# Value projection regrouped into one 512-column-wide seven-product block, with its place in the step order, buffers and background work rearranged

A Trainium2 kernel in Tile, reviewed for correctness before it was run.

## The reference

~~~python
import math
import jax, jax.numpy as jnp
from jax import lax
import numpy as np
D_MODEL = 1024
BATCH = 1
SEQ = 1024
DEPTH = 1
DA_HEADS = 8
DA_HEAD_DIM = 64
DA_V_DIM = 2 * DA_HEAD_DIM
DA_QK_WIDTH = 2 * DA_HEADS * DA_HEAD_DIM
DA_WIDTH = DA_HEADS * DA_V_DIM
GLA_HEADS = 4
GLA_K_DIM = 128
GLA_V_DIM = 256
GLA_QK_WIDTH = GLA_HEADS * GLA_K_DIM
GLA_WIDTH = GLA_HEADS * GLA_V_DIM
GLA_GATE_RANK = 16
GLA_GATE_NORMALIZER = 16.0
GLA_CHUNK = 64
MIX_WIDTH = DA_WIDTH + GLA_WIDTH
Q_BLOCK = 128
NORM_EPS = 1e-6
IN_SPLITS = (DA_QK_WIDTH, DA_QK_WIDTH, DA_WIDTH, DA_WIDTH,
             GLA_QK_WIDTH, GLA_QK_WIDTH, GLA_WIDTH, GLA_WIDTH, GLA_GATE_RANK)
IN_WIDTH = sum(IN_SPLITS)
kernel_name = "hymba_diffattn_gla_sandwich"
def rms_norm(x, g):
    xf = x.astype(jnp.float32)
    y = xf * lax.rsqrt(jnp.mean(xf * xf, axis=-1, keepdims=True) + NORM_EPS)
    return (y * g.astype(jnp.float32)).astype(x.dtype)
def split_columns(z):
    parts, start = [], 0
    for w in IN_SPLITS:
        parts.append(z[..., start:start + w])
        start += w
    return parts
def diff_attention(q, k, v, lam):
    B, S = q.shape[:2]
    nb = S // Q_BLOCK
    q = q * (DA_HEAD_DIM ** -0.5)
    q_blocks = jnp.moveaxis(q.reshape(B, nb, Q_BLOCK, DA_HEADS, 2, DA_HEAD_DIM), 1, 0)
    key_pos = jnp.arange(S)
    def block(args):
        qb, bi = args
        s = jnp.einsum('bqhmd,bkhmd->bhmqk', qb, k).astype(jnp.float32)
        q_pos = bi * Q_BLOCK + jnp.arange(Q_BLOCK)
        mask = key_pos[None, :] <= q_pos[:, None]
        p = jax.nn.softmax(jnp.where(mask, s, -jnp.inf), axis=-1)
        w = p[:, :, 0] - lam * p[:, :, 1]
        return jnp.einsum('bhqk,bkhv->bqhv', w.astype(v.dtype), v)
    out = lax.map(block, (q_blocks, jnp.arange(nb)))
    return jnp.moveaxis(out, 0, 1).reshape(B, S, DA_HEADS, DA_V_DIM)
def gla_chunked(q, k, v, log_a):
    B, S, H, dk = q.shape
    dv = v.shape[-1]
    C = GLA_CHUNK
    N = S // C
    f32 = jnp.float32
    def chunks(t):
        return t.astype(f32).reshape(B, N, C, H, t.shape[-1]).transpose(0, 3, 1, 2, 4)
    q = chunks(q) * (dk ** -0.5)
    k = chunks(k)
    v = chunks(v)
    b = jnp.cumsum(chunks(log_a), axis=3)
    b_last = b[:, :, :, -1, :]
    q_dec = q * jnp.exp(b)
    k_inv = k * jnp.exp(-b)
    k_tail = k * jnp.exp(b_last[:, :, :, None, :] - b)
    causal = jnp.tril(jnp.ones((C, C), dtype=bool))
    attn = jnp.where(causal, jnp.einsum('bhnik,bhnjk->bhnij', q_dec, k_inv), 0.0)
    o_intra = jnp.einsum('bhnij,bhnjv->bhniv', attn, v)
    def step(state, xs):
        qd, kt, vc, dl = xs
        o = jnp.einsum('bhck,bhkv->bhcv', qd, state)
        state = state * dl[..., None] + jnp.einsum('bhck,bhcv->bhkv', kt, vc)
        return state, o
    xs = (jnp.moveaxis(q_dec, 2, 0), jnp.moveaxis(k_tail, 2, 0),
          jnp.moveaxis(v, 2, 0), jnp.moveaxis(jnp.exp(b_last), 2, 0))
    state0 = jnp.zeros((B, H, dk, dv), f32)
    _, o_inter = lax.scan(step, state0, xs)
    o = o_intra + jnp.moveaxis(o_inter, 0, 2)
    return o.transpose(0, 2, 3, 1, 4).reshape(B, S, H, dv)
def hybrid_layer(x, layer_idx, pre_g, post_g, w_in, w_gk_up, b_gk,
                 lq1, lk1, lq2, lk2, subln_g, gla_g, w_out):
    B, S, _ = x.shape
    h = rms_norm(x, pre_g)
    z = jnp.einsum('bsd,de->bse', h, w_in)
    qa, ka, va, ga, qb, kb, vb, gb, gk_low = split_columns(z)
    lam_init = 0.8 - 0.6 * math.exp(-0.3 * layer_idx)
    lam = (jnp.exp(jnp.sum(lq1.astype(jnp.float32) * lk1.astype(jnp.float32)))
           - jnp.exp(jnp.sum(lq2.astype(jnp.float32) * lk2.astype(jnp.float32)))
           + lam_init)
    oa = diff_attention(qa.reshape(B, S, DA_HEADS, 2, DA_HEAD_DIM),
                        ka.reshape(B, S, DA_HEADS, 2, DA_HEAD_DIM),
                        va.reshape(B, S, DA_HEADS, DA_V_DIM), lam)
    oa = rms_norm(oa, subln_g) * (1.0 - lam_init)
    oa = oa.reshape(B, S, DA_WIDTH) * jax.nn.silu(ga)
    gk = jnp.einsum('bsr,re->bse', gk_low, w_gk_up) + b_gk
    log_a = jax.nn.log_sigmoid(gk.astype(jnp.float32)) / GLA_GATE_NORMALIZER
    ob = gla_chunked(qb.reshape(B, S, GLA_HEADS, GLA_K_DIM),
                     kb.reshape(B, S, GLA_HEADS, GLA_K_DIM),
                     vb.reshape(B, S, GLA_HEADS, GLA_V_DIM),
                     log_a.reshape(B, S, GLA_HEADS, GLA_K_DIM))
    ob = rms_norm(ob, gla_g).astype(x.dtype)
    ob = ob.reshape(B, S, GLA_WIDTH) * jax.nn.silu(gb)
    y = jnp.einsum('bse,ed->bsd', jnp.concatenate([oa, ob], axis=-1), w_out)
    return x + rms_norm(y, post_g)
def setup_inputs(seed: int = 0) -> dict:
    key = jax.random.key(seed)
    ks = jax.random.split(key, 14)
    f32 = jnp.float32
    L = DEPTH
    return {
        "x": jax.random.normal(ks[0], (BATCH, SEQ, D_MODEL), f32),
        "pre_norm_g": 1.0 + 0.02 * jax.random.normal(ks[1], (L, D_MODEL), f32),
        "post_norm_g": 1.0 + 0.02 * jax.random.normal(ks[2], (L, D_MODEL), f32),
        "w_in": jax.random.normal(ks[3], (L, D_MODEL, IN_WIDTH), f32) * D_MODEL ** -0.5,
        "w_gk_up": jax.random.normal(ks[4], (L, GLA_GATE_RANK, GLA_QK_WIDTH), f32) * GLA_GATE_RANK ** -0.5,
        "b_gk": 0.01 * jax.random.normal(ks[5], (L, GLA_QK_WIDTH), f32),
        "lambda_q1": 0.1 * jax.random.normal(ks[6], (L, DA_HEAD_DIM), f32),
        "lambda_k1": 0.1 * jax.random.normal(ks[7], (L, DA_HEAD_DIM), f32),
        "lambda_q2": 0.1 * jax.random.normal(ks[8], (L, DA_HEAD_DIM), f32),
        "lambda_k2": 0.1 * jax.random.normal(ks[9], (L, DA_HEAD_DIM), f32),
        "attn_subln_g": 1.0 + 0.02 * jax.random.normal(ks[10], (L, DA_V_DIM), f32),
        "gla_norm_g": 1.0 + 0.02 * jax.random.normal(ks[11], (L, GLA_V_DIM), f32),
        "w_out": jax.random.normal(ks[12], (L, MIX_WIDTH, D_MODEL), f32) * MIX_WIDTH ** -0.5,
    }
def reference(x, pre_norm_g, post_norm_g, w_in, w_gk_up, b_gk, lambda_q1, lambda_k1,
              lambda_q2, lambda_k2, attn_subln_g, gla_norm_g, w_out):
    for l in range(DEPTH):
        x = hybrid_layer(x, l, pre_norm_g[l], post_norm_g[l], w_in[l], w_gk_up[l], b_gk[l],
                         lambda_q1[l], lambda_k1[l], lambda_q2[l], lambda_k2[l],
                         attn_subln_g[l], gla_norm_g[l], w_out[l])
    return x
_drawn_inputs = setup_inputs
def setup_inputs(seed=0):
    import zlib
    import numpy as np
    out = dict(_drawn_inputs(seed))
    spreads = {}
    factors = {'post_norm_g': 3.944,
     'b_gk': 8.0,
     'lambda_q1': 4.685,
     'lambda_k2': 8.0,
     'attn_subln_g': 5.6,
     'gla_norm_g': 5.111}
    for name, (base, spread) in spreads.items():
        noise = np.random.default_rng([zlib.crc32(name.encode()), seed]).standard_normal(out[name].shape)
        drawn = base * np.exp(spread * noise) if base else spread * noise
        out[name] = __import__('jax').numpy.asarray(drawn.astype(out[name].dtype))
    for name, factor in factors.items():
        out[name] = (out[name] * factor).astype(out[name].dtype)
    return out
~~~

## The kernel before

This version passed the check below.

Parts that the change does not touch are left out, as marked.

~~~python
from contextlib import ExitStack, nullcontext
import concourse.bass as bass
import concourse.tile as tile
from concourse import mybir
from concourse.masks import make_identity
from concourse._compat import with_exitstack
F32 = mybir.dt.float32
F32R = mybir.dt.float32r
AF = mybir.ActivationFunctionType
ALU = mybir.AluOpType
PSUM = bass.MemoryType.PSUM
P = 128
S = 1024
D = 1024
NT = S // P
KT = D // P
HB = 4
DA_HEADS = 8
GLA_HEADS = 4
EPS = 1e-6
BIG = 1e30
LAM_INIT = 0.2
QA, KA, VA, GA, QB, KB, VB, GB, GKL = 0, 1024, 2048, 3072, 4096, 4608, 5120, 6144, 7168
GK_RANK = 16
QSCALE = 128.0 ** -0.5
# ... lines 26 to 43 left out
):
# ... lines 45 to 48 left out
    def cols(half):
        return slice(half * 512, half * 512 + 512)
    const = ctx.enter_context(tc.tile_pool(name="const", bufs=1))
    pre_g = const.tile([P, KT], F32, name="pre_g")
    ident = const.tile([P, P], F32, name="ident")
    make_identity(nc, ident)
    eps_t = const.tile([P, 1], F32, name="eps_t")
    pool.memset(eps_t, EPS)
    ones = const.tile([P, P], F32R, name="ones")
    pool.memset(fp(ones), 1.0)
    NZ = 512
    maskt = const.tile([P, NZ + P], F32, name="maskt")
# ... lines 61 to 65 left out
    dsteps = [const.tile([P, NT], F32, name=f"dstep{g}") for g in range(GLA_HEADS)]
    bgk = const.tile([P, GLA_HEADS], F32, name="bgk")
    sub_g = const.tile([P, 1], F32, name="sub_g")
    gla_g = const.tile([P, 2], F32, name="gla_g")
    lam = const.tile([P, 1], F32, name="lam")
    lams = const.tile([P, 2], F32, name="lams")
    qk_d = {
        n: [tc.dram_tile([2, 2, 64, S], F32, name=f"{n}{h}_d") for h in range(DA_HEADS)]
        for n in "qk"
    }
    v_d = [tc.dram_tile([2, P, NT, P], F32, name=f"v{h}_d") for h in range(DA_HEADS)]
    g_d = [tc.dram_tile([P, S], F32, name=f"g{h}_d") for h in range(DA_HEADS)]
    gq_d = [tc.dram_tile([3, P, S], F32, name=f"gq{g}_d") for g in range(GLA_HEADS)]
    gv_d = [tc.dram_tile([2, P, NT, P], F32, name=f"gv{g}_d") for g in range(GLA_HEADS)]
    gg_d = [tc.dram_tile([2, P, S], F32, name=f"gg{g}_d") for g in range(GLA_HEADS)]
    mixd = tc.dram_tile([D, S], F32, name="mixd")
    mixe = tc.dram_tile([NT, 2, P, 8, P], F32, name="mixe")
    wod = [tc.dram_tile([2, P, D], F32, name=f"wo{e}_d") for e in range(2 * D // P)]
    yd = [[tc.dram_tile([P, 512], F32, name=f"y{st}{dh}_d") for dh in range(2)] for st in range(NT)]
    psum = ctx.enter_context(tc.tile_pool(name="psum", bufs=1, space=PSUM))
    def bank(i, shape, name):
        return psum.tile(shape, F32, tag=f"b{i}", name=name)
    free = list(range(8))
    def take_bank(shape, name):
        i = free.pop(0)
        return bank(i, shape, name), i
    def mm(*a, **k):
        tc.keep_in_program_order(pe.matmul(*a, **k))
    def tr(dst, src):
        tc.keep_in_program_order(pe.transpose(dst, src, ident))
    edge = ctx.enter_context(tc.tile_pool(name="edge", bufs=1, side="right"))
    pool.memset(edge.tile([P, 120], F32, name="edge"), 0.0)
    hw = ctx.enter_context(tc.tile_pool(name="hw", bufs=1, side="right", reuse_waits="tile"))
    hpool_cm = tc.tile_pool(name="hpool", bufs=1, side="right")
    hpool = hpool_cm.__enter__()
    H = {}
    def block(n):
        if n not in H:
            pool_h, pieces = (hpool, 1) if n in ("s3", "s4") else (hw, 2)
            H[n] = [
                [
                    pool_h.tile(
                        [P, HB // pieces, 512], F32R, tag=f"{n}_{part}{i}", name=f"{n}_{part}"
                    )
                    for i in range(pieces)
# ... lines 111 to 113 left out
        return H[n]
    def at(part, j):
        per = HB // len(part)
        return part[j // per][:, j % per]
    for n in ("h11", "h12"):
        block(n)
    kp = ctx.enter_context(tc.tile_pool(name="kp", bufs=1))
    ap_cm = tc.tile_pool(name="ap", bufs=1)
    ap = ap_cm.__enter__()
    def t2k(tag, bufs, name, dt=F32, shape=(P, 512)):
        return ap.tile(list(shape), dt, tag=tag, name=name, bufs=bufs)
    def t_c(name, dt=F32):
        return t2k("c", 4, name, dt)
    def t_st(name, dt=F32):
        return t2k("st", 4, name, dt)
    pairs = [("VB", g, VB + 256 * g) for g in range(4)]
    pairs += [("KA", 0, KA), ("QA", 0, QA), ("QB", 0, QB), ("KB", 0, KB)]
    pairs += [("GB", g, GB + 256 * g) for g in range(2)]
    pairs += [("QB", 2, QB + 256), ("KB", 2, KB + 256)]
    pairs += [("GB", g, GB + 256 * g) for g in range(2, 4)]
    for h in (0, 4):
        pairs += [("VA", h, VA + h * P), ("VA", h + 2, VA + h * P + 256)]
        pairs += [(n, h + 2, c + h * P + 256) for n, c in (("KA", KA), ("QA", QA)) if not h]
        pairs += [(n, 4, c + 512) for n, c in (("KA", KA), ("QA", QA)) if h]
    pairs += [("GA", g, GA + g * P) for g in range(0, DA_HEADS, 2)]
    pairs += [("KA", 6, KA + 768), ("QA", 6, QA + 768)]
    def wide(p):
        return pairs[p][0] in ("VA", "VB")
    raws = {}
    def load_raw(p, halves=(0, 1)):
        if p >= len(pairs):
            return
        c0 = pairs[p][2]
        for kh in halves:
            if kh not in raws.setdefault(p, {}):
                r = ap.tile([P, HB, 256], F32, tag="raw", name="w_raw", bufs=4)
                rows = slice(kh * 512, kh * 512 + 512)
                sp.dma_start(r, w_in[0, rows, c0 : c0 + 256].rearrange("(k p) c -> p k c", p=P))
                raws[p][kh] = r
    EARLY = 5
    order = [(0, 1), (1, 1), (0, 2), (1, 2), (2, 1), (3, 1), (2, 2), (3, 2), (4, 1), (4, 2)]
    n_early = len(order)
    y, z = len(pairs) - 2, len(pairs) - 1
    groups = []
    for p in range(y):
        if wide(p) and p % 2:
            groups[-1].append(p)
        else:
            groups.append([p])
    for prev, group in zip([[]] + groups, groups):
        for n in (1, 2, 5, 6, 4, 7):
            if (group[0], n) not in order[:n_early]:
                order += [(p, n) for p in group]
            if n == (7 - len(group) if group[0] < EARLY else 2):
                order += [(p, 3) for p in prev]
    i = order.index((1, 4))
    order[i : i + 2] = order[i + 1], order[i]
    order += [(y, 1), (y, 2), (y - 1, 3), (y, 5), (z, 1), (z, 2), (z, 5), (y, 6), (z, 6), (y, 4)]
    order += [(y, 7), (z, 4), (z, 7), (y, 3), (z, 3)]
    LEAD = 8
    ws, ws_wide, early = {}, {}, {}
    def load_early(p):
        c0 = pairs[p][2]
        if wide(p):
            early[p] = [kp.tile([P, HB, 256], F32, tag=f"ks{i}", name="w_early") for i in range(2)]
        else:
            r = kp.tile([P, 2, HB, P], F32, tag="ks0", name="w_early")
            early[p] = [r[:, 0], r[:, 1]]
        for kh, r in enumerate(early[p]):
            rows = slice(kh * 512, kh * 512 + 512)
            n = 256 if wide(p) else P
            sp.dma_start(r, w_in[0, rows, c0 : c0 + n].rearrange("(k p) c -> p k c", p=P))
    def prepare(i):
        if i >= len(order) or i in ws:
            return
        if i < 4:
            act_ins, dve_ins = normed[0][:2]
            with tc.issue_after(act_ins.ins), tc.issue_after(dve_ins.ins):
                make_weights(i)
        else:
            make_weights(i)
    def fetch_raw(p, n, i):
        if not wide(p):
            load_raw(p)
            if i >= n_early:
                load_raw(p + 1)
        elif p >= 4 or p == 0:
            load_raw(p)
            if p and n == 1:
                load_raw(p + 1)
            if n == 4:
                load_raw(p + 2, (0,))
                if p == 0:
                    load_raw(3, (0,))
            elif n == 7:
                if p == 0:
                    load_raw(3, (1,))
                else:
                    load_raw(p + 2, (1,))
        else:
            if n == 5:
                load_raw(2, (1,))
            elif n == 4:
                load_raw(4, (0,))
            elif n == 7:
                load_raw(4, (1,))
    def make_weights(i):
        p, n = order[i]
        if wide(p) and p % 2:
            ws[i] = ws_wide[p - 1, n]
            return
        if p in early and n < 3:
            src = early[p][n - 1]
        else:
            fetch_raw(p, n, i)
            if wide(p):
                (b11, b21), (b12, b22) = ([raws[q].get(kh) for kh in range(2)] for q in (p, p + 1))
            else:
                top, bot = raws[p][0], raws[p][1]
                b11, b12 = top[:, :, :P], top[:, :, P:]
                b21, b22 = bot[:, :, :P], bot[:, :, P:]
            def sub(dst, a, b):
                dve.tensor_tensor(dst, a, b, ALU.subtract)
                return dst
            if n == 5:
                src = sub(b11, b12, b11)
            elif n == 6:
                src = sub(b11, b22, b11)
            elif n == 4:
                src = sub(b21, b21, b11)
            elif n == 7:
                src = sub(b12, b22, b12)
            else:
                src = {1: b11, 2: b21, 3: b22}[n]
        if wide(p):
            w = [ap.tile([P, HB, 256], F32R, tag="ring", name="w", bufs=NRING) for _ in range(2)]
            ws_wide[p, n] = w
        else:
            w2 = ap.tile([P, 2, HB, P], F32R, tag="ring", name="w", bufs=NRING)
            w = [w2[:, 0], w2[:, 1]]
        act.copy(w[0], src)
        dve.tensor_tensor(w[1], src, fp(w[0]), ALU.subtract)
        ws[i] = w
    LEFT = {1: "h11", 2: "h12", 3: "s4", 4: "h22", 5: "s1", 6: "s2", 7: "s3"}
    NRING = 5
    def multiply(i, ps, start):
        p, n = order[i]
        hi, lo = H[LEFT[n]]
        w = ws.pop(i)
        if not wide(p):
            for j, (a, b) in enumerate(((0, hi), (1, hi), (0, lo))):
                for k in range(HB):
                    mm(
                        ps, w[a][:, k, :], at(b, k),
                        start=(start and j == 0 and k == 0), stop=(j == 2 and k == HB - 1),
                        skip_group_check=not start,
                    )
            return
        for j, (a, b) in enumerate(((0, hi), (1, hi), (0, lo))):
            for k in range(HB):
                for t in range(2):
                    c = (p % 2 * 2 + t) * P
                    mm(
                        ps[:, t * 256 : t * 256 + 256], at(b, k)[:, c : c + P], w[a][:, k, :],
                        start=(start and j == 0 and k == 0 and t == 0),
                        stop=(j == 2 and k == HB - 1), skip_group_check=True,
                    )
    decs = {}
    def take(kind, n, half, unit, c):
        cs = cols(half)
        if kind in ("QA", "KA"):
            h = n + unit
            ending = made[0] > len(order) - LEAD
            if ending and order[made[0] - 1][1] == 7:
                raw = ap.tile([P, 2, 512], F32R, tag="raw", name="qk_st", bufs=4)
                hi, lo = raw[:, 0], raw[:, 1]
            else:
                hi, lo = t_st("qk_hi", F32R), c.bitcast(F32R)
            scale = -0.125 if kind == "QA" else 1.0
            act.activation(hi, c, AF.Copy, scale=scale)
            dve.scalar_tensor_tensor(lo, c, scale, fp(hi), ALU.mult, ALU.subtract)
            d = qk_d["q" if kind == "QA" else "k"][h]
            for t, src in enumerate((hi, lo)):
                for m in range(2):
                    ins = sp.dma_start(d[m, t, :, cs], fp(src)[64 * m : 64 * m + 64])
                    if ending:
                        tc.keep_in_program_order(ins)
        elif kind in ("GA", "GB"):
            g = t_st("g")
            act.activation(g, c, AF.Exp, scale=-1.0)
            act.activation(g, g, AF.Ln, bias=1.0)
            act.activation(g, g, AF.Exp, scale=-1.0)
            dve.tensor_tensor(c, c, g, ALU.mult)
            d = g_d[n + unit] if kind == "GA" else gg_d[n][unit]
            sp.dma_start(d[:, cs], c)
        elif kind == "QB":
            g = n + unit
            e_q, _ = decs[g]
            qd = t_st("gqd")
            dve.scalar_tensor_tensor(c, c, QSCALE, e_q[:, cs], ALU.mult, ALU.mult)
            dve.tensor_tensor(
# ... lines 315 to 318 left out
            )
            for t, src in enumerate((c, qd)):
                sp.dma_start(gq_d[g][t, :, cs], src)
        else:
            g = n + unit
            dve.tensor_tensor(c, c, decs[g][1][:, cs], ALU.mult)
            sp.dma_start(gq_d[g][2, :, cs], c)
    def take_values(p, half, unit, p0, p1):
        kind, n, _ = pairs[p - p % 2]
        tiles = slice(half * 4 + p % 2 * 2, half * 4 + p % 2 * 2 + 2)
        p0, p1 = (t.rearrange("p (n u c) -> p u n c", u=2, c=P) for t in (p0, p1))
        if kind == "VB":
            st = t_st("gv_st").rearrange("p (u n c) -> p u n c", u=2, c=P)
            dve.tensor_tensor(st, p0, p1, ALU.add)
            for u in range(2):
                sp.dma_start(gv_d[n + unit][u, :, tiles, :], st[:, u])
        else:
            c, hi = t_c("c"), t_st("v_hi", F32R)
            c, hi, lo = (
                t.rearrange("p (u n c) -> p u n c", u=2, c=P) for t in (c, hi, c.bitcast(F32R))
            )
            dve.tensor_tensor(c, p0, p1, ALU.add)
            act.copy(hi, c)
            dve.tensor_tensor(lo, c, fp(hi), ALU.subtract)
            for t, src in enumerate((hi, lo)):
                for u in range(2):
                    sp.dma_start(v_d[n + 2 * unit + u][t, :, tiles, :], fp(src[:, u]))
    sums = {}
    def step(i):
        p, n = order[i]
        kind, m, _ = pairs[p]
        def snap(k, ps):
            other = k == "s3" and (wide(p) or p >= len(pairs) - 2)
            b[k] = t_c("s") if other else t2k("s", 4, "s")
            act.copy(b[k], ps)
        b = sums.setdefault(p, {})
        name = {1: "x", 2: "y", 5: "z", 6: "x", 4: "y", 7: "x", 3: "z"}[n]
        if n in (1, 2, 4, 5):
            b[name], b["i" + name] = take_bank([P, 512], name)
        ps = b[name]
        multiply(i, ps, n not in (6, 7, 3))
        def done(half, unit, p0, p1):
            if wide(p):
                return take_values(p, half, unit, p0, p1)
            c = t_c("c")
            dve.tensor_tensor(c, p0, p1, ALU.add)
            take(kind, m, half, unit, c)
        if n == 1:
            snap("s1", ps)
        elif n == 2:
            done(0, 0, ps, b["s1"])
            free.append(b["iy"])
        elif n == 6:
            snap("s2", ps)
        elif n == 7:
            snap("s3", ps)
            free.append(b["ix"])
            done(1, 1, b["z"], b["s3"])
            done(1, 0, b["y"], b["s3"])
            free.append(b["iy"])
        elif n == 3:
            done(0, 1, ps, b["s2"])
            free.append(b["iz"])
    dec_n = [0]
    def t_dec(name):
        dec_n[0] += 1
        return kp.tile([P, S], F32, tag=("k0", "k1", "q0", "q1")[dec_n[0] % 4], name=name)
    xs, x2 = [], []
    def load_x(st):
        if st < 4:
            if st % 2 == 0:
                tag = ("s3_hi0", "s3_lo0")[st // 2]
                x2.append(hpool.tile([P, 2, D], F32, tag=tag, name="x2"))
# ... lines 392 to 400 left out
    def norm_x(*sts):
        n = len(sts)
        ssq = const.tile([P, 4, n], F32, tag=f"ssq{sts[0]}", name="ssq", bufs=1)
        for i, st in enumerate(sts):
            junk = hw.tile([P, D], F32, tag=("s2_hi0", "s2_lo0")[st % 2], name="junk")
# ... lines 406 to 429 left out
    for st in range(4):
        scale_x(st, cols(1))
    def put(ps, k, dst, j):
        hi, lo = dst
        act.activation(at(hi, j), ps, AF.Copy, scale=pre_g[:, k : k + 1])
# ... lines 435 to 437 left out
    f1 = [hpool.tile([P, HB, 512], F32, tag=f"s4_{n}0", name=f"f1{n}") for n in ("hi", "lo")]
# ... lines 439 to 456 left out
    def blocks(j):
# ... lines 458 to 469 left out
        dve.scalar_tensor_tensor(s1, pss[1], pre_g[:, k : k + 1], h21, ALU.mult, ALU.add)
        parts("s1", j, s1)
        h11 = f1[0][:, j]
        dve.tensor_tensor(h21, h11, h21, ALU.subtract)
        dve.tensor_tensor(h11, s1, h11, ALU.subtract)
        parts("s2", j, h11)
        parts("s3", j, h21)
    made = [0]
    fill = []
    wo_todo = [(e % 16, dh) for e in range(8, 24) for dh in range(2)]
    wo_open, spare = [], []
    def wo_step(n):
        if n in (1, 6) and wo_open:
            e, dh, raw = wo_open.pop()
            hi = t_c("wo_hi", F32R)
            act.copy(hi, raw)
            lo = (spare[0][:, 1] if spare else raw).bitcast(F32R)
            dve.tensor_tensor(lo, raw, fp(hi), ALU.subtract)
            for t, src in enumerate((hi, lo)):
                pool.dma_start(wod[e][t][:, cols(dh)], fp(src))
        if n in ((1, 6) if spare else (2, 4)) and wo_todo and not wo_open:
            e, dh = wo_todo.pop(0)
            raw = ap.tile([P, 512], F32, tag="t4", name="wo_raw", bufs=1)
            src = w_out[0, e * P : (e + 1) * P, cols(dh)]
            if len(wo_todo) == 31:
                sp.dma_start(raw, src)
            else:
                tc.keep_in_program_order(pool.dma_start(raw, src))
            wo_open.append((e, dh, raw))
    def go(n):
        for _ in range(n):
            i = made[0]
            if i == len(order):
                return
            made[0] = i + 1
            for a in range(4):
                prepare(i + a)
            step(i)
            if order[i][0] > EARLY and not (wide(order[i][0]) and order[i][0] % 2):
                wo_step(order[i][1])
            if fill and next(fill[0], 0) == 0:
                fill.pop(0)
    prepare(0)
    first(0)
    for i in range(1, 4):
        prepare(i)
    go(1)
    first(1)
    go(2)
    norm_x(4, 5)
    norm_x(6, 7)
    go(1)
    for j in range(HB):
        blocks(j)
        go(1)
    go(2)
    s4 = [kp.tile([P, 2, 512], F32, tag=f"k{i}", name="s4") for i in range(2)]
    for j in range(HB):
        dve.tensor_tensor(s4[j // 2][:, j % 2], f1[1][:, j], f1[0][:, j], ALU.subtract)
    for j in range(HB):
        parts("s4", j, s4[j // 2][:, j % 2])
    gkl = kp.tile([P, S], F32R, tag="ks0", name="gkl")
    ku = kp.tile([P, 2, 512], F32R, tag="ks1", name="ku")
    up, keep = ku[:, 0], fp(ku)[:, 1]
    def low_rank():
        R = GK_RANK
        pool.memset(keep, 1.0)
        pool.memset(keep.rearrange("p (c i) -> p c i", i=64)[:, :, 0:1], 0.0)
        gk_up = t_c("gk_up")[:R]
        sp.dma_start(gk_up, w_gk_up[0])
        wl2 = kp.tile([P, KT + HB, 64], F32R, tag="q0", name="wl2")
        wd = t_c("wd").rearrange("p (k r) -> p k r", r=R)
        wd, wl = wd[:, KT : KT + HB], wd[:, :KT]
        sp.dma_start(wl, w_in[0, :, GKL : GKL + GK_RANK].rearrange("(k p) c -> p k c", p=P))
        pool.memset(fp(wl2), 0.0)
        dve.tensor_tensor(wd, wl[:, HB:], wl[:, :HB], ALU.subtract)
        for dst, src in ((wl2[:, :KT], wl), (wl2[:, KT:], wd)):
            dve.tensor_copy(dst[:, :, :R], src)
            dve.tensor_tensor(dst[:, :, 32 : 32 + R], src, fp(dst[:, :, :R]), ALU.subtract)
        pool.memset(fp(gkl), 0.0)
        pool.memset(fp(up), 0.0)
# ... lines 551 to 576 left out
    def decay(g):
# ... lines 578 to 586 left out
        act.activation(t, t, AF.Ln, bias=1.0)
        dve.tensor_tensor(t, b, t, ALU.subtract)
        for half in range(2):
            cs = cols(half)
            dve.tensor_tensor_scan(b[:, cs], keep, t[:, cs], 0.0, ALU.mult, ALU.add)
        b4 = b.rearrange("p (n c i) -> p n c i", c=2, i=64)
        dstep = dsteps[g]
        last = const.tile([P, NT, 2], F32, tag="last", name="last", bufs=2)
        dve.tensor_copy(last, b4[:, :, :, 63])
        dve.tensor_tensor(
            b4[:, :, 0, :], b4[:, :, 0, :],
            last[:, :, 0:1].to_broadcast([P, NT, 64]), ALU.subtract,
        )
        dve.tensor_copy(dstep[:, 0:1], last[:, 0, 0:1])
        dve.tensor_tensor(dstep[:, 1:], last[:, 1:, 0], last[:, :-1, 1], ALU.add)
        act.activation(dstep, dstep, AF.Exp, scale=1.0 / 16)
        act.activation(t, b, AF.Exp, scale=-1.0 / 16)
        act.activation(b, b, AF.Exp, scale=1.0 / 16)
        decs[g] = b, t
    go(6)
    sp.dma_start(bgk, b_gk[0].rearrange("(t p) -> p t", p=P))
    low_rank()
    go(9)
    decay(0)
    go(7)
    decay(1)
    sp.dma_start(sub_g, attn_subln_g[0].rearrange("(p o) -> p o", o=1))
    dve.tensor_scalar(sub_g, sub_g, 1.0 - LAM_INIT, None, ALU.mult)
    sp.dma_start(gla_g, gla_norm_g[0].rearrange("(t p) -> p t", p=P))
    lam4 = t_c("lam4").rearrange("p (a b) -> p a b", b=128)[:, :, :64]
    for i, src in enumerate((lambda_q1, lambda_k1, lambda_q2, lambda_k2)):
        sp.dma_start(lam4[:, i, :], src[0:1, :].to_broadcast([P, 64]))
    for i in range(2):
        dve.tensor_tensor(lam4[:, 2 * i, :], lam4[:, 2 * i, :], lam4[:, 2 * i + 1, :], ALU.mult)
        dve.tensor_reduce(lams[:, i : i + 1], lam4[:, 2 * i, :], mybir.AxisListType.X, ALU.add)
    act.activation(lams, lams, AF.Exp)
    dve.tensor_tensor(lam, lams[:, 0:1], lams[:, 1:2], ALU.subtract)
    dve.tensor_scalar(lam, lam, LAM_INIT, None, ALU.add)
    go(order.index((8, 2)) - made[0])
    go(2)
    decay(2)
    go(7)
    decay(3)
    loaded = {}
    def gla_loads(g, half):
        if g < GLA_HEADS and (g, half) not in loaded:
            cs = cols(half)
            kq = kp.tile([P, 2, 512], F32, tag="q0", name="kq")
            v = kp.tile([P, 2, 4, P], F32, tag="k0", name="gv")
            if not spare:
                spare.append(kp.tile([P, 2, 512], F32, tag="q1", name="gqd"))
# ... lines 638 to 640 left out
            for t in range(2):
                sp.dma_start(v[:, t], gv_d[g][t, :, half * 4 : half * 4 + 4, :])
            sp.dma_start(qd, gq_d[g][1, :, cs])
            loaded[g, half] = kq, v, qd
        return loaded.get((g, half))
    def gla(g):
        u = None
        for half in range(2):
            cs = cols(half)
            kq, v, qd = gla_loads(g, half)
            gates = kp.tile([P, 2, 512], F32, tag="ks1", name="gg")
            yield
            o = kp.tile([P, 2, 512], F32, tag="ks0", name="go")
            an = kp.tile([P, 2, 4, P], F32, tag="k1", name="gan")
            a, kn = an[:, 0], an[:, 1]
            pa, ib = take_bank([P, 4, P], "pa")
            for i in range(4):
                c = slice(i * P, i * P + P)
                mm(pa[:, i, :], kq[:, 0, c], kq[:, 1, c], start=True, stop=True)
            free.append(ib)
            act.copy(a, pa)
            pool.affine_select(
                a, a, [[0, 4], [1, P]], ALU.is_ge, 0.0, base=0, channel_multiplier=-1
            )
            pk, ib = take_bank([P, 4, P], "pk")
            for i in range(4):
                tr(pk[:, i, :], kq[:, 0, i * P : i * P + P])
# ... lines 668 to 675 left out
            for m in range(2):
# ... lines 677 to 683 left out
                for i in range(min(2, NT - 1 - n)):
                    u1, u = u, ap.tile([P, 256], F32, tag="gu", name="gu", bufs=5)
# ... lines 686 to 712 left out
            sqs = kp.tile([P, 2, 512], F32, tag="k1", name="sqs")
# ... lines 714 to 717 left out
            hl = kp.tile([P, 2, 512], F32R, tag="k1", name="sq_hl")
# ... lines 719 to 724 left out
            for i in range(2):
                mm(ms, ones, hl[:, i], start=(i == 0), stop=(i == 1))
            r = t_c("r")
            act.activation(r, ms, AF.Ln, bias=eps_t, scale=1.0 / 256)
            free.append(ib)
            act.activation(r, r, AF.Exp, scale=-0.5)
            m_hi = gates.bitcast(F32R)
            for t in range(2):
# ... lines 733 to 735 left out
                dve.tensor_tensor(o[:, t], o[:, t], gates[:, t], ALU.mult)
                act.copy(m_hi[:, t], o[:, t])
                m_lo = o[:, t].bitcast(F32R)
                dve.tensor_tensor(m_lo, o[:, t], fp(m_hi[:, t]), ALU.subtract)
                for i, src in enumerate((m_hi[:, t], m_lo)):
                    sp.dma_start(
                        mixe[half * 4 : half * 4 + 4, i, :, 2 * g + t, :].rearrange("s p c -> p s c"),
# ... lines 743 to 748 left out
    def load_qk(h, n, half):
        if h % 2 and half == 0 and n != "q":
            t = smps[0].tile([P, 2, 512], F32R, tag=f"{n}0", name=f"{n}0")
        else:
            t = kp.tile([P, 2, 512], F32R, tag=f"{n}{half}", name=f"{n}{half}")
        for m in range(2):
            d = qk_d["q" if n == "q" else "k"][h][m, :, :, cols(half)]
            if n != "ks":
                ins = sp.dma_start(fp(t[:, m]), d.rearrange("t p s -> (t p) s"))
            else:
                for i in range(2):
                    ins = sp.dma_start(fp(t[64 * i : 64 * i + 64, m]), d[1 - i])
        qk_load[:] = [ins.ins]
        qk[h, n, half] = t
    qk, smps, qk_load = {}, [], []
    go(order.index((12, 5)) - made[0])
    fill.append(chain(*(gla(g) for g in range(GLA_HEADS))))
    go(len(order) - made[0] - LEAD)
    for _ in fill[0] if fill else ():
        pass
    fill.clear()
    for n in ("q", "k", "ks"):
        load_qk(0, n, 1)
# ... lines 772 to 776 left out
    def weights(e):
        i = e % 8
        wo[e] = [
            hw.tile(
                [P, D], F32R, tag=f"{('h11', 'h12', 's1', 'h22')[i // 2]}_{n}{i % 2}", name=f"wo_{n}"
            )
            for n in ("hi", "lo")
        ]
        engine = sp if e < E else pool
        for t in range(2):
            ins = engine.dma_start(fp(wo[e][t]), wod[e][t])
            if e >= E:
                tc.keep_in_program_order(ins)
    n_mix = [0]
    def mix_tiles():
        n_mix[0] += 1
        return [
            hw.tile([P, 8, P], F32R, tag=f"s2_{n}{n_mix[0] % 2}", name=f"m_{n}")
            for n in ("hi", "lo")
        ]
    def mix(st):
        part = mix_tiles()
        for t in range(2):
            ins = sp.dma_start(fp(part[t]), mixe[st, t])
            if st < 2:
                tc.keep_in_program_order(ins)
# ... lines 803 to 813 left out
    hpool_cm.__exit__(None, None, None)
    order_b = list(free)
    assert len(order_b) == 8
    SC, TR, PO, Y = order_b[:3], order_b[3:5], order_b[5], order_b[6:]
    def merge(*streams):
        now = [st[0] for st in streams]
        live = [iter(st[3]) for st in streams]
        until = [None] * len(streams)
        while any(live):
            ready = [i for i, it in enumerate(live) if it and (until[i] is None or until[i]())]
            i = min(ready, key=lambda i: now[i])
            now[i] = max(now[i], min(now[k] for k in ready))
            c = next(live[i], None)
            until[i] = None
            if c is None:
                live[i] = None
            elif callable(c):
                until[i] = c
            else:
                begin, end, cost, _ = streams[i]
                now[i] += c * (end - begin) / cost
    smp_cm = tc.tile_pool(name="sm", bufs=1, reuse_waits="tile")
    smp = smp_cm.__enter__()
    smps.append(smp)
    pp = ctx.enter_context(tc.tile_pool(name="pp", bufs=1, side="right", reuse_waits="tile"))
    stored, last_mix = [], {}
    def pin(first, ins):
        if first:
            tc.keep_in_program_order(ins)
    def parts_of(n):
        return [(0, n)] if n <= 512 else [(0, 512), (512, n)]
    def load_v(h):
        v = [smp.tile([P, NT, P], F32R, tag="v", name=f"v{t}", bufs=4) for t in range(2)]
        for t in range(2):
            with tc.issue_after(qk_load[0]) if h else nullcontext():
                ins = sp.dma_start(fp(v[t]), v_d[h][t])
            if h == 0:
                tc.keep_in_program_order(ins)
        return v
    v_first = load_v(0)
    n_sc, n_tr = [0], [0]
    def sc_bank(name, shape):
# ... lines 856 to 861 left out
    def scores(h, qb):
        n = (qb + 1) * P
        qc = slice(qb % 4 * P, qb % 4 * P + P)
        st = const.tile([P, 6], F32, tag="stt", name="stt", bufs=4)
        p0 = pp.tile([P, n], F32, tag=f"p0_{qb}", name="p0", bufs=1 + (qb > 5))
        p1 = smp.tile([P, S], F32, tag="p1", name="p1", bufs=2)
        for m, p in enumerate((p0, p1)):
            q = qk[h, "q", qb // 4][:, m, qc]
            parts = parts_of(n)
            if h == DA_HEADS - 1 and (qb, m) in ((1, 1), (0, 0), (0, 1)):
                parts = [(0, 512)]
            for i, (a, b) in enumerate(parts):
                sc = sc_bank("sc", [P, 512])
                for j, name in enumerate(("k", "ks")):
                    for half in range(2):
                        lo, hi = max(a, half * 512), min(b, half * 512 + 512)
                        if lo < hi:
                            mm(
                                sc[:, lo - a : hi - a], q,
                                qk[h, name, half][:, m, lo - half * 512 : hi - half * 512],
                                start=(j == 0), stop=(j == 1),
                            )
                e = min(b, n)
                last = i == len(parts) - 1
                behind = tc.issue_after(lowest[0]) if (h, qb) == (0, NT - 2) else nullcontext()
                with behind:
# ... lines 888 to 930 left out
    def turn(h, half, kts):
# ... lines 932 to 937 left out
        hi = smp.tile([P, 512], F32R, tag="wt_hi", name="wt_hi", bufs=3)
        lo = smp.tile([P, 512], F32R, tag="wt_lo", name="wt_lo", bufs=3)
# ... lines 940 to 954 left out
    def attn_norm(h, half, o):
        if h < DA_HEADS - 1:
            gate = smp.tile([P, 512], F32, tag="gate", name="gate", bufs=2)
        else:
            gate = kp.tile([P, 512], F32, tag=("q1", "k1")[half], name="gate")
        with tc.issue_after(qk_load[0]):
            sp.dma_start(gate, g_d[h][:, cols(half)])
        sq = smp.tile([P, 512], F32, tag="r", name="sq", bufs=1)
        hl = smp.tile([P, 512], F32R, tag="sq_hl", name="sq_hl", bufs=1)
        fold = smp.tile([P, 512], F32, tag="fold", name="fold", bufs=1)
# ... lines 965 to 978 left out
        r = smp.tile([P, 512], F32, tag="r", name="r", bufs=1)
# ... lines 980 to 990 left out
    def all_values():
        AHEAD = 2
# ... lines 993 to 1004 left out
        for i, (h, half, kts) in enumerate(units):
# ... lines 1006 to 1016 left out
            if kts == (0,):
                o = smp.tile([P, 512], F32, tag="o", name="o", bufs=3)
# ... lines 1019 to 1037 left out
    wop = ctx.enter_context(tc.tile_pool(name="wop", bufs=1, side="right", reuse_waits="tile"))
    mix_load = []
    def load_mix(st, e, n, pool_d=None):
        rows = slice(st * P, (st + 1) * P)
        if pool_d:
            raw = pool_d.tile([P, 4, P], F32, tag="m_raw", name="m_raw", bufs=4)
        else:
            raw = wop.tile([P, 4, P], F32, tag="m_raw", name="m_raw", bufs=4)
        mix_load[:] = [sp.dma_start(raw[:, :n, :], md[:, e : e + n, rows]).ins]
        return raw
    def mix_part(st, e, n, raw=None, pool_d=None):
        raw = load_mix(st, e, n, pool_d) if raw is None else raw
        if pool_d:
            hi, lo = (
                pool_d.tile([P, 4, P], F32R, tag=f"m_{p}", name=f"m_{p}", bufs=4) for p in ("hi", "lo")
# ... lines 1053 to 1073 left out
    def y_tile(ps):
        y = smp.tile([P, 512], F32, tag="yst", name="yst", bufs=2)
# ... lines 1076 to 1147 left out
    def sums_of(n):
        if n not in sums_so_far:
            yp = sums_so_far[n] = kp.tile([P, 2, 512], F32, tag=("k0", "ks0", "q0")[n], name="yp")
# ... lines 1151 to 1172 left out
    LAST, ENDS = 2, [4, 5, 6, 7, 0, 1, 2, 3]
# ... lines 1174 to 1190 left out
    T = 8 * 36.0
    LAG, SOON = 34.0, 2.0
# ... lines 1193 to 1202 left out
    fin = ctx.enter_context(tc.tile_pool(name="fin", bufs=3, reuse_waits="tile"))
    post_g = fin.tile([P, D], F32, name="post_g", bufs=1)
# ... lines 1205 to 1207 left out
    def fetch(n):
# ... lines 1209 to 1213 left out
        if n > 2:
            yps[n] = [fin.tile([P, 512], F32, name="yp", bufs=6) for _ in range(2)]
            for dh in range(2):
                sp.dma_start(yps[n][dh], yd[st][dh])
        if n >= NT - LAST:
            xts[n] = fin.tile([P, D], F32, name="xt", bufs=2)
# ... lines 1220 to 1229 left out
    def finish(n):
        st = ENDS[n]
        rows = slice(st * P, (st + 1) * P)
        y = fin.tile([P, D], F32, name="y")
        ssq = const.tile([P, 4, 1], F32, tag="end_ssq", name="ssq", bufs=3)
        for dh in range(2):
            for e in range((8, 8, 7 - 3 * dh)[n] if n < 3 else 4, 8):
                last_times(st, dh, parts_d[st], e)
            junk = fin.tile([P, 512], F32, name="junk", bufs=2)
# ... lines 1239 to 1283 left out
_INS = [
# ... lines 1285 to 1287 left out
_TC = {"schedule_with_timeline_sim": True}
_OUTS = [((1, 1024, 1024), "float32")]
def kernel(**inputs):
# ... lines 1291 to 1297 left out
    for name in _INS:
        a = _np.ascontiguousarray(inputs[name])
        arrays[f"in_{name}_dram"] = a
        args.append(nc.dram_tensor(f"in_{name}_dram", a.shape, _mybir.dt.from_np(a.dtype), kind="ExternalInput").ap())
    for i, (shape, dtype) in enumerate(_OUTS):
        dt = _mybir.dt.from_np(_np.dtype(dtype))
        args.append(nc.dram_tensor(f"out_{i}_dram", shape, dt, kind="ExternalOutput").ap())
# ... lines 1305 to 1310 left out
~~~

## The change

The attention value projection now runs as one seven-product block over all 1024 columns. Two entries of `pairs` each take two token tiles per half, and every weight is streamed 512 columns wide. This halves the number of value weight preparations and gives each output tile a full PSUM bank. The values move late in the order, after the gates. Their extra weight quadrants and the `s3` sums borrow the `kp` buffers that the gated linear attention uses earlier, and that background work starts sooner.

~~~diff
--- before.py
+++ after.py
@@ -72,9 +72,9 @@
     qk_d = {
         n: [tc.dram_tile([2, 2, 64, S], F32, name=f"{n}{h}_d") for h in range(DA_HEADS)]
         for n in "qk"
     }
-    v_d = [tc.dram_tile([2, P, NT, P], F32, name=f"v{h}_d") for h in range(DA_HEADS)]
+    v_d = [tc.dram_tile([4, 2, P, NT, P], F32, name=f"v{u}_d") for u in range(2)]
     g_d = [tc.dram_tile([P, S], F32, name=f"g{h}_d") for h in range(DA_HEADS)]
     gq_d = [tc.dram_tile([3, P, S], F32, name=f"gq{g}_d") for g in range(GLA_HEADS)]
     gv_d = [tc.dram_tile([2, P, NT, P], F32, name=f"gv{g}_d") for g in range(GLA_HEADS)]
     gg_d = [tc.dram_tile([2, P, S], F32, name=f"gg{g}_d") for g in range(GLA_HEADS)]
@@ -126,50 +126,67 @@
         return t2k("c", 4, name, dt)
     def t_st(name, dt=F32):
         return t2k("st", 4, name, dt)
     pairs = [("VB", g, VB + 256 * g) for g in range(4)]
-    pairs += [("KA", 0, KA), ("QA", 0, QA), ("QB", 0, QB), ("KB", 0, KB)]
-    pairs += [("GB", g, GB + 256 * g) for g in range(2)]
+    pairs += [("KA", 0, KA), ("QB", 0, QB), ("KB", 0, KB), ("GB", 0, GB)]
     pairs += [("QB", 2, QB + 256), ("KB", 2, KB + 256)]
-    pairs += [("GB", g, GB + 256 * g) for g in range(2, 4)]
-    for h in (0, 4):
-        pairs += [("VA", h, VA + h * P), ("VA", h + 2, VA + h * P + 256)]
-        pairs += [(n, h + 2, c + h * P + 256) for n, c in (("KA", KA), ("QA", QA)) if not h]
-        pairs += [(n, 4, c + 512) for n, c in (("KA", KA), ("QA", QA)) if h]
+    pairs += [("GB", g, GB + 256 * g) for g in range(1, 4)]
+    pairs += [("QA", 0, QA)]
+    pairs += [(n, h, c + h * P) for h in (2, 4) for n, c in (("KA", KA), ("QA", QA))]
     pairs += [("GA", g, GA + g * P) for g in range(0, DA_HEADS, 2)]
+    VALS = (len(pairs), len(pairs) + 1)
+    pairs += [("VA", t, VA) for t in (0, 2)]
     pairs += [("KA", 6, KA + 768), ("QA", 6, QA + 768)]
     def wide(p):
-        return pairs[p][0] in ("VA", "VB")
+        return pairs[p][0] == "VB"
     raws = {}
     def load_raw(p, halves=(0, 1)):
         if p >= len(pairs):
             return
+        if p in VALS:
+            return load_values("b11")
         c0 = pairs[p][2]
         for kh in halves:
             if kh not in raws.setdefault(p, {}):
                 r = ap.tile([P, HB, 256], F32, tag="raw", name="w_raw", bufs=4)
                 rows = slice(kh * 512, kh * 512 + 512)
                 sp.dma_start(r, w_in[0, rows, c0 : c0 + 256].rearrange("(k p) c -> p k c", p=P))
                 raws[p][kh] = r
+    value_raws = {}
+    def load_values(name):
+        if name not in value_raws:
+            c0 = VA + (name[2] == "2") * 512
+            r0 = (name[1] == "2") * 512
+            value_raws[name] = []
+            for i, tag in enumerate({"b12": ("q0", "k0"), "b22": ("k1", "ks0")}.get(name, ("raw",) * 2)):
+                if tag == "raw":
+                    r = ap.tile([P, 2, 512], F32, tag=tag, name="v_raw", bufs=4)
+                else:
+                    r = kp.tile([P, 2, 512], F32, tag=tag, name="v_raw")
+                rows = slice(r0 + i * 256, r0 + i * 256 + 256)
+                sp.dma_start(r, w_in[0, rows, c0 : c0 + 512].rearrange("(k p) c -> p k c", p=P))
+                value_raws[name].append(r)
     EARLY = 5
     order = [(0, 1), (1, 1), (0, 2), (1, 2), (2, 1), (3, 1), (2, 2), (3, 2), (4, 1), (4, 2)]
     n_early = len(order)
     y, z = len(pairs) - 2, len(pairs) - 1
     groups = []
-    for p in range(y):
+    for p in range(VALS[0]):
         if wide(p) and p % 2:
             groups[-1].append(p)
         else:
             groups.append([p])
     for prev, group in zip([[]] + groups, groups):
         for n in (1, 2, 5, 6, 4, 7):
             if (group[0], n) not in order[:n_early]:
                 order += [(p, n) for p in group]
-            if n == (7 - len(group) if group[0] < EARLY else 2):
+            if n == (7 - len(group) if group[0] < EARLY else 1 if group[0] == 10 else 2):
                 order += [(p, 3) for p in prev]
     i = order.index((1, 4))
     order[i : i + 2] = order[i + 1], order[i]
-    order += [(y, 1), (y, 2), (y - 1, 3), (y, 5), (z, 1), (z, 2), (z, 5), (y, 6), (z, 6), (y, 4)]
+    va, vb = VALS
+    order += [(va, 1), (va - 1, 3), (vb, 1)] + [(p, n) for n in (2, 5, 6, 7, 4, 3) for p in VALS]
+    order += [(y, 1), (y, 2), (y, 5), (z, 1), (z, 2), (z, 5), (y, 6), (z, 6), (y, 4)]
     order += [(y, 7), (z, 4), (z, 7), (y, 3), (z, 3)]
     LEAD = 8
     ws, ws_wide, early = {}, {}, {}
     def load_early(p):
@@ -196,32 +213,48 @@
         if not wide(p):
             load_raw(p)
             if i >= n_early:
                 load_raw(p + 1)
-        elif p >= 4 or p == 0:
-            load_raw(p)
-            if p and n == 1:
-                load_raw(p + 1)
+        elif p == 0:
+            load_raw(0)
             if n == 4:
-                load_raw(p + 2, (0,))
-                if p == 0:
-                    load_raw(3, (0,))
+                load_raw(2, (0,))
+                load_raw(3, (0,))
             elif n == 7:
-                if p == 0:
-                    load_raw(3, (1,))
-                else:
-                    load_raw(p + 2, (1,))
+                load_raw(3, (1,))
         else:
             if n == 5:
                 load_raw(2, (1,))
             elif n == 4:
                 load_raw(4, (0,))
             elif n == 7:
                 load_raw(4, (1,))
+    def value_weights(n):
+        for name in {1: ("b11", "b21"), 2: ("b12",), 5: ("b22",), 3: ()}.get(n, ()):
+            load_values(name)
+        if n in (7, 4):
+            load_raw(y if n == 7 else z)
+        b11, b12, b21, b22 = (value_raws.get(name) for name in ("b11", "b12", "b21", "b22"))
+        src = {1: b11, 2: b21, 5: b11, 6: b11, 7: b12, 4: b21, 3: b22}[n]
+        sums = {5: ((b11, b12),), 6: ((b11, b22), (b21, b21)), 7: ((b12, b22),)}.get(n, ())
+        for dst, a in sums:
+            for i in range(2):
+                dve.tensor_tensor(dst[i], a[i], (b12 if n == 7 else b11)[i], ALU.subtract)
+        his, los = [], []
+        for i in range(2):
+            his.append(ap.tile([P, 2, 512], F32R, tag="ring", name="w", bufs=NRING))
+            act.copy(his[i], src[i])
+        for i in range(2):
+            los.append(ap.tile([P, 2, 512], F32R, tag="ring", name="w", bufs=NRING))
+            dve.tensor_tensor(los[i], src[i], fp(his[i]), ALU.subtract)
+        return his, los
     def make_weights(i):
         p, n = order[i]
-        if wide(p) and p % 2:
+        if (wide(p) and p % 2) or p == VALS[1]:
             ws[i] = ws_wide[p - 1, n]
+            return
+        if p in VALS:
+            ws[i] = ws_wide[p, n] = value_weights(n)
             return
         if p in early and n < 3:
             src = early[p][n - 1]
         else:
@@ -277,8 +310,21 @@
                         ps[:, t * 256 : t * 256 + 256], at(b, k)[:, c : c + P], w[a][:, k, :],
                         start=(start and j == 0 and k == 0 and t == 0),
                         stop=(j == 2 and k == HB - 1), skip_group_check=True,
                     )
+    def multiply_values(i, pss, start):
+        p, n = order[i]
+        hi, lo = H[LEFT[n]]
+        w = ws.pop(i)
+        for j, (a, b) in enumerate(((0, hi), (0, lo), (1, hi))):
+            for k in range(HB):
+                for u, ps in enumerate(pss):
+                    c = ((p - VALS[0]) * 2 + u) * P
+                    mm(
+                        ps, at(b, k)[:, c : c + P], w[a][k // 2][:, k % 2, :],
+                        start=(start and j == 0 and k == 0), stop=(j == 2 and k == HB - 1),
+                        skip_group_check=True,
+                    )
     decs = {}
     def take(kind, n, half, unit, c):
         cs = cols(half)
         if kind in ("QA", "KA"):
@@ -323,30 +369,57 @@
             g = n + unit
             dve.tensor_tensor(c, c, decs[g][1][:, cs], ALU.mult)
             sp.dma_start(gq_d[g][2, :, cs], c)
     def take_values(p, half, unit, p0, p1):
-        kind, n, _ = pairs[p - p % 2]
+        n = pairs[p - p % 2][1]
         tiles = slice(half * 4 + p % 2 * 2, half * 4 + p % 2 * 2 + 2)
         p0, p1 = (t.rearrange("p (n u c) -> p u n c", u=2, c=P) for t in (p0, p1))
-        if kind == "VB":
-            st = t_st("gv_st").rearrange("p (u n c) -> p u n c", u=2, c=P)
-            dve.tensor_tensor(st, p0, p1, ALU.add)
-            for u in range(2):
-                sp.dma_start(gv_d[n + unit][u, :, tiles, :], st[:, u])
-        else:
-            c, hi = t_c("c"), t_st("v_hi", F32R)
-            c, hi, lo = (
-                t.rearrange("p (u n c) -> p u n c", u=2, c=P) for t in (c, hi, c.bitcast(F32R))
+        st = t_st("gv_st").rearrange("p (u n c) -> p u n c", u=2, c=P)
+        dve.tensor_tensor(st, p0, p1, ALU.add)
+        for u in range(2):
+            sp.dma_start(gv_d[n + unit][u, :, tiles, :], st[:, u])
+    def take_heads(tile, unit, p0, p1):
+        c, hi = t_c("c"), t_st("v_hi", F32R)
+        lo = c.bitcast(F32R)
+        dve.tensor_tensor(c, p0, p1, ALU.add)
+        act.copy(hi, c)
+        dve.tensor_tensor(lo, c, fp(hi), ALU.subtract)
+        for t, src in enumerate((hi, lo)):
+            sp.dma_start(
+                v_d[unit][:, t, :, tile, :].rearrange("u p c -> p u c"),
+                fp(src).rearrange("p (u c) -> p u c", c=P),
             )
-            dve.tensor_tensor(c, p0, p1, ALU.add)
-            act.copy(hi, c)
-            dve.tensor_tensor(lo, c, fp(hi), ALU.subtract)
-            for t, src in enumerate((hi, lo)):
-                for u in range(2):
-                    sp.dma_start(v_d[n + 2 * unit + u][t, :, tiles, :], fp(src[:, u]))
     sums = {}
+    def step_values(i):
+        p, n = order[i]
+        state = sums.setdefault(p, [{}, {}])
+        name = {1: "x", 2: "y", 5: "z", 6: "x", 4: "y", 7: "x", 3: "z"}[n]
+        if n in (1, 2, 5, 4):
+            for b in state:
+                b[name], b["i" + name] = take_bank([P, 512], name)
+        multiply_values(i, [b[name] for b in state], n not in (6, 7, 3))
+        if n == 7:
+            s3 = kp.tile([P, 2, 512], F32, tag="ks1" if p == VALS[0] else "q1", name="s3")
+        for u, b in enumerate(state):
+            t = (p - VALS[0]) * 2 + u
+            ps = b[name]
+            if n in (1, 6):
+                k = "s1" if n == 1 else "s2"
+                b[k] = t2k("s", 4, "s")
+                act.copy(b[k], ps)
+            elif n == 7:
+                b["s3"] = s3[:, u]
+                act.copy(b["s3"], ps)
+                free.append(b["ix"])
+                take_heads(4 + t, 1, b["z"], b["s3"])
+            elif n != 5:
+                half, unit, k = {2: (0, 0, "s1"), 4: (1, 0, "s3"), 3: (0, 1, "s2")}[n]
+                take_heads(half * 4 + t, unit, ps, b[k])
+                free.append(b["i" + name])
     def step(i):
         p, n = order[i]
+        if p in VALS:
+            return step_values(i)
         kind, m, _ = pairs[p]
         def snap(k, ps):
             other = k == "s3" and (wide(p) or p >= len(pairs) - 2)
             b[k] = t_c("s") if other else t2k("s", 4, "s")
@@ -504,12 +577,13 @@
             made[0] = i + 1
             for a in range(4):
                 prepare(i + a)
             step(i)
-            if order[i][0] > EARLY and not (wide(order[i][0]) and order[i][0] % 2):
+            if order[i][0] > EARLY and order[i][0] not in VALS:
                 wo_step(order[i][1])
-            if fill and next(fill[0], 0) == 0:
-                fill.pop(0)
+            for _ in range(2 if order[i][0] in VALS else 1):
+                if fill and next(fill[0], 0) == 0:
+                    fill.pop(0)
     prepare(0)
     first(0)
     for i in range(1, 4):
         prepare(i)
@@ -621,12 +695,11 @@
         dve.tensor_reduce(lams[:, i : i + 1], lam4[:, 2 * i, :], mybir.AxisListType.X, ALU.add)
     act.activation(lams, lams, AF.Exp)
     dve.tensor_tensor(lam, lams[:, 0:1], lams[:, 1:2], ALU.subtract)
     dve.tensor_scalar(lam, lam, LAM_INIT, None, ALU.add)
-    go(order.index((8, 2)) - made[0])
-    go(2)
+    go(order.index((6, 3)) + 1 - made[0])
     decay(2)
-    go(7)
+    go(4)
     decay(3)
     loaded = {}
     def gla_loads(g, half):
         if g < GLA_HEADS and (g, half) not in loaded:
@@ -760,9 +833,9 @@
                     ins = sp.dma_start(fp(t[64 * i : 64 * i + 64, m]), d[1 - i])
         qk_load[:] = [ins.ins]
         qk[h, n, half] = t
     qk, smps, qk_load = {}, [], []
-    go(order.index((12, 5)) - made[0])
+    go(order.index((9, 3)) + 1 - made[0])
     fill.append(chain(*(gla(g) for g in range(GLA_HEADS))))
     go(len(order) - made[0] - LEAD)
     for _ in fill[0] if fill else ():
         pass
@@ -845,9 +918,9 @@
     def load_v(h):
         v = [smp.tile([P, NT, P], F32R, tag="v", name=f"v{t}", bufs=4) for t in range(2)]
         for t in range(2):
             with tc.issue_after(qk_load[0]) if h else nullcontext():
-                ins = sp.dma_start(fp(v[t]), v_d[h][t])
+                ins = sp.dma_start(fp(v[t]), v_d[h // 4][h % 4, t])
             if h == 0:
                 tc.keep_in_program_order(ins)
         return v
     v_first = load_v(0)
~~~

## The check

The check is the build for the chip, then a run in the instruction-level simulator with its race detector on. The run must end, and the outputs must be finite and agree with the reference within bounds. The ways it can end:

A. it passes
B. a data race: two accesses to the same memory (SBUF, PSUM or DRAM) that nothing orders, a PSUM bank conflict among them
C. a semaphore race: a wait that different increments can meet, or an increment or clear that is not ordered with a wait and can change what the wait sees
D. deadlock or hang: instructions wait on each other for ever, whether the build finds the cycle, the simulator stops, or the run times out
E. NaN or inf turns up in an output or on the way
F. wrong values: finite, but they differ from the reference by more than the check allows
G. a read of memory that was never written or still holds another tile's data, or an access out of bounds
H. the build refuses the kernel: no space, an operand or instruction that the hardware rules do not allow, or a check of the builder such as low-precision accumulation
I. the chip stops the program with an error

## The review, before the run

**Algebra.** `value_weights` forms T1 at n=5, then T2 and `b21-T2` at n=6, then `b22-b12` at n=7. Bank x collects products 1, 6, 7; z collects 5, 3; y holds 2, then 4. Running 7 before 4 is safe because C21 is now taken at n=4 from the saved `s3`. Safe.

**Layout.** `w[a][k // 2][:, k % 2, :]` matches the 256-row loads. `v_d[unit][:, t, :, tile, :]` matches the read `v_d[h // 4][h % 4, t]`. Safe.

**PSUM.** Each output has its own bank, so a `start` cannot clear a neighbour (the Trainium skill's PSUM page gives the clear as the whole 2 KiB bank). From (23,5) to (23,6), x and z hold 4+4 = 8 banks and `free` is empty. A `gla` step calling `take_bank` there would fail at once. Fill gets 82 turns before (22,1), but the yield count is partly hidden. This is a lesser doubt.

**Ring.** (22,1) takes four slots and (21,3) the fifth. Later sets wait only on earlier matmuls. Safe.

**Raw slots.** b11 and b21 fill all four. `load_raw(y)` follows b11's last read. `load_raw(z)` is written before b21's last read but can simply wait, as prefetches did before. Safe.

**"s" tag.** Pair 21's `s2` is released by (21,3). The four `s1` tiles then fit. Safe.

**Borrowed `kp` tags, each with one buffer.** b12 takes q0 and k0, b22 takes k1 and ks0, and `s3` takes ks1 for pair 22 and q1 for pair 23. q1 already holds `spare[0]`, allocated at the first `gla_loads`. Its second half is the scratch in `wo_step`: `lo = (spare[0][:, 1] if spare else raw).bitcast(F32R)`. That tile is released only after its last access in the whole trace, so the `wo_step` calls must be counted.

- `wo_todo` holds 32 items. Calls begin at pair 6, and each pair opens two.
- Pairs 6 to 9 open items 0–7, on n=2 and n=4. Pair 10 opens item 8 at n=2, before `spare` exists, and item 9 at n=6.
- From then on each pair opens at n=1 and n=6. Pair p opens 2(p−6) and 2(p−6)+1.
- Pair 21 opens item 30 at (21,1) and item 31 at (21,6). Item 31 can only close on a later call with n=1 or n=6.
- Value steps make no call: `order[i][0] not in VALS`. The next qualifying step is (24,1), after all the value steps.

So `spare[0]` is still written at (24,1), while `s3` for pair 23 claims q1 at (23,7). The resulting waits are:

1. `act.copy(b["s3"], ps)` at (23,7) needs q1, hence the release of `spare[0]`.
2. That release needs item 31's subtraction into `lo` and its store, traced at (24,1).
3. The subtraction needs `hi = t_c("wo_hi", F32R)`, a tile of tag "c".
4. Tiles of one tag are first written in code order. The "c" tiles of `take_heads` at (23,7) precede `wo_hi`.
5. Those tiles are first written by `dve.tensor_tensor(c, p0, p1, ALU.add)` with p1 = `s3`, which needs step 1.

This is a closed cycle. Reordering cannot open it, and more "c" buffers would not either, because the order within the tag is fixed. In the old version item 31 opened at (23,6) and closed at (24,1), with no other tile claiming q1 between them.

**Races, semaphores, numerics.** Ordering is generated from tile accesses. The hi/lo split is unchanged in form. Nothing suspicious.

**Least trusted place:** tag "q1" for `s3` against the still-open `wo_step` item.

Chances: A 8%, B 2%, C 1%, D 77%, E 1%, F 2%, G 2%, H 6%, I 1%.

Forecast: D

## The result

The version deadlocked.

~~~text
DeadlockException: Deadlock detected!
Tile k1_5866 (needed by I-5867, InstDMACopy from kernel.py::830) is waiting for a slot of tag 'k1' (without tag= or offset=, a tile's tag is its name) of pool 'kp' (bufs=1); all of that tag's slots are held by v_raw_5192.
Tile ks0_5877 (needed by I-5878, InstDMACopy from kernel.py::833) is waiting for a slot of tag 'ks0' (without tag= or offset=, a tile's tag is its name) of pool 'kp' (bufs=1); all of that tag's slots are held by v_raw_5194.
Tile m_hi_5945 (needed by I-5947, InstDMACopy from kernel.py::873) is waiting for a slot of tag 's2_hi1' of pool 'hw' (bufs=1); all of that tag's slots are held by s2_hi_504.
Tile q0_6395 (needed by I-6396, InstDMACopy from kernel.py::830) is waiting for a slot of tag 'q0' (without tag= or offset=, a tile's tag is its name) of pool 'kp' (bufs=1); all of that tag's slots are held by q0_5882.
Tile k0_6648 (needed by I-6649, InstDMACopy from kernel.py::830) is waiting for a slot of tag 'k0' (without tag= or offset=, a tile's tag is its name) of pool 'kp' (bufs=1); all of that tag's slots are held by k0_5869.
Tile ks1_5872 (needed by I-5873, InstDMACopy from kernel.py::833) is waiting for a slot of tag 'ks1' (without tag= or offset=, a tile's tag is its name) of pool 'kp' (bufs=1); all of that tag's slots are held by s3_5504.
Tile s3_5553 (needed by I-5554, InstTensorCopy from kernel.py::411) is waiting for a slot of tag 'q1' of pool 'kp' (bufs=1); all of that tag's slots are held by gqd_2514.
Tile w_5523 (needed by I-5524, InstTensorCopy from kernel.py::245) is waiting for a slot of tag 'ring' of pool 'ap' (bufs=5); all of that tag's slots are held by w_5444, w_5446, w_5448, w_5450, w_5521.
Tile y_5613 (needed by I-5615, InstMatmult from kernel.py::93) is waiting for a slot of tag 'b5' of pool 'psum' (bufs=1); all of that tag's slots are held by x_5206.
If the tiles on a line above must be live at the same time, raise bufs= for their tag or give some of them another tag.
  line 1378, in kernel: with _tile.TileContext(nc, **_TC) as tc:
~~~

## The repair

A later version passed the same check. Against the failing version:

~~~diff
--- before.py
+++ after.py
@@ -572,19 +572,19 @@
     def go(n):
         for _ in range(n):
             i = made[0]
             if i == len(order):
                 return
             made[0] = i + 1
             for a in range(4):
                 prepare(i + a)
             step(i)
-            if order[i][0] > EARLY and order[i][0] not in VALS:
+            if order[i][0] >= EARLY and order[i][0] not in VALS:
                 wo_step(order[i][1])
             for _ in range(2 if order[i][0] in VALS else 1):
                 if fill and next(fill[0], 0) == 0:
                     fill.pop(0)
     prepare(0)
     first(0)
     for i in range(1, 4):
         prepare(i)
     go(1)
~~~

## Why

**Fault.** Two new lines meet on tag `q1` of pool `kp`, which has one buffer. `step_values` takes `s3 = kp.tile(..., tag="ks1" if p == VALS[0] else "q1", name="s3")`, so pair 23's sums need `q1`. The guard `order[i][0] > EARLY and order[i][0] not in VALS` leaves the last `wo_step` item open across every value step. That item's scratch is `spare[0][:, 1]`, and `spare[0]` is the `gqd` tile that already holds `q1`.

**Arithmetic.** `wo_todo` has 32 items and each qualifying pair opens two. Pairs 6 to 21 are 16 pairs, so all 32 get opened, item 31 at (21,6). Closing it needs one more qualifying step with n of 1 or 6. The value steps are skipped, so that step is (24,1), after all of them.

**Code order of holder and waiter.** `gqd` is made at the first `gla_loads`. Its last access is traced at (24,1), where the lo half is computed and stored. Between those points stands (23,7), which asks for `q1`.

**Matching the numbers.** Counting tiles and instructions in code order, with `w_5444` to `w_5450` as the n=4 weights:
- Step (23,6) adds 24 matmuls and two `s` tiles with their copies, up to 5479.
- Step (22,7) adds 24 matmuls, which puts its `s3` at 5504.
- Its two copies and two `take_heads` calls end at 5520.
- The n=3 weights follow at 5521, 5523, 5525 and 5527.
- 24 more matmuls put the `s3` of (23,7) at 5553.

All of these agree with the message. The count leaves no room for any `gla` instruction in that stretch.

**The cycle.** I-5554, `act.copy(b["s3"], ps)` at (23,7), waits for `gqd_2514` to leave `q1`. That waits for item 31's close at (24,1). The close writes `t_c("wo_hi", F32R)`, a tag "c" tile. The "c" tiles of (23,7) come earlier in the code, and their first write adds `s3`. Tiles of one tag are first written in code order, so the close waits for I-5554.

The message has no line for tag "c", so this last link comes from the ordering rule and the code. It fits that `s3_5504` is still held. Its last readers are the adds of (22,4), which write "c" tiles behind those of (23,7).

**Other lines, downstream.** `y_5613` counts out to (23,4). It takes the bank that pair 23's x gives up only after I-5554. `w_5523` needs the ring slots of the n=4 weights, which the (23,4) matmuls release. `v_raw_5192` and `v_raw_5194` are the b22 halves, which the n=3 weights still have to read. The remaining tiles (`k1_5866`, `ks0_5877`, `ks1_5872`, `q0_6395`, `k0_6648`, `m_hi_5945`) come later in the code. How each hangs on the cycle is partly in lines left out.

**Repair.** The one changed line is `order[i][0] >= EARLY`. Pair 5 now also opens two items, so pair p opens 2(p−5) and 2(p−5)+1. Pair 20 opens items 30 and 31, and (21,1) closes item 31. `wo_todo` is then empty, so the scratch's last use is traced before (22,1).

`gqd` can therefore leave `q1` before (23,7), and no wait leads forward past it. This is a cure: the backward dependence is gone and no check is bypassed. It depends on a count, however. Two more items, or one qualifying pair fewer before the values, would bring the fault back. Putting pair 23's `s3` under a tag without such a holder would avoid that, given space (not run).

The evidence does not settle which `gla` access of `gqd` is the last one. The passing repair shows only that it comes early enough.

## On a chip

The fault is in slot allocation and stops the build, so no program reaches a chip and nothing runs wrongly there. The objection is still a real one: pair 23's `s3` and the open item's scratch claim the same bytes in an order that cannot be met. This rests on the code and the tool message; no chip run is shown.

## The review in hindsight

The review was right, in both letter and cause. The deciding step was counting the `wo_step` calls: "Item 31 can only close on a later call with n=1 or n=6", followed by finding that the value steps make no such call. It then set (24,1) against the claim on `q1` at (23,7). The tool names exactly that pair, `s3_5553` and `gqd_2514`.

Its closing link through tag "c" was also needed. Without it the close at (24,1) could have been scheduled ahead of (23,7). The tool prints no line for that tag, and the review's remark that more "c" buffers would not help agrees with that.

Its comparison with the old version holds when counted. There, skipping pairs 15 and 19 left 16 qualifying pairs up to pair 23, the close fell at (24,1), and no printed tile claimed `q1` in between. No real flaw shows. The doubt about `free` running empty while `gla` is live did not come up in the run.

## What to carry to other kernels

When a change borrows a single-buffer tag, list every tile already holding it and find that tile's last access in code order, including accesses through aliases such as a scratch slice used by a background helper. When background work advances once per step, recount its opens and closes after any change to the step order or to which steps qualify; opening the last item is not the same as finishing it. A late access closes a cycle if its own tile must queue, within a tag, behind work that waits for the borrowed slot, and more buffers on that tag do not change the order.
